# A change to a kernel

A Trainium2 kernel in raw Bass. Each change is traced through the code before it is run; then its result is given, and at the end why.

## The inputs

From the reference program:

~~~python
D_MODEL = 1024
BATCH = 1
SEQ = 512
DEPTH = 2
GRID_W = 64
CTX_LEN = 256
ROPE_BASE = 10000.0
Q_BLOCK = 128
EPS = 1e-6
MLA_HEADS = D_MODEL // 128
MLA_NOPE = 64
MLA_ROPE = 32
MLA_QK = MLA_NOPE + MLA_ROPE
MLA_V = 64
Q_LORA = 3 * D_MODEL // 8
KV_LORA = D_MODEL // 4
MLA_IN = Q_LORA + KV_LORA + MLA_ROPE
CONV_CH = D_MODEL // 2
CONV_K = 31
EVEN_IN = MLA_IN + 2 * CONV_CH
EVEN_OUT = MLA_HEADS * MLA_V + CONV_CH
RW_N = 64
RW_HEADS = D_MODEL // 128
RW_DIM = RW_HEADS * RW_N
DECAY_LORA = 64
ICLR_LORA = 64
GATE_LORA = 128
SHIFT_K = 3
RW_IN = 3 * RW_DIM + 2 * DECAY_LORA + 2 * ICLR_LORA + GATE_LORA
GN_EPS = 64e-5
NA_HEADS = D_MODEL // 128
NA_DIM = 64
WIN_H = 8
WIN_W = 16
NA_IN = 3 * NA_HEADS * NA_DIM
ODD_IN = RW_IN + NA_IN
ODD_OUT = RW_DIM + NA_HEADS * NA_DIM
N_EXPERTS = 16
D_EXPERT = D_MODEL
EC_FACTOR = 2
N_HEADS = 16
HEAD_DIM = D_MODEL // N_HEADS
HD = N_HEADS * HEAD_DIM
ROT_DIM = HEAD_DIM // 4
ROPE_THETA = 500000.0
N_KV_GROUPS = 2
CMP_LEN = 32
def setup_inputs(seed=0):
    out = dict(first_inputs(seed))
    for name, value in second_inputs(seed + 1).items():
        if name != "x":
            out[name + "_2"] = value
    return out
def setup_inputs(seed=0):
    import zlib
    import numpy as np
    out = dict(_drawn_inputs(seed))
    spreads = {}
    factors = {'norm1_g': 3.21,
     'mla_q_norm': 8.0,
     'mla_kv_norm': 7.194,
     'mla_q_g': 8.0,
     'mla_k_g': 8.0,
     'cv_dw_b': 5.405,
     'cv_ln_g': 4.174,
     'cv_ln_b': 8.0,
     'rw_w2': 4.635,
     'rw_k_k': 4.117,
     'rw_k_a': 3.308,
     'rw_r_k': 2.944,
     'rw_gn_g': 5.622,
     'rw_gn_b': 8.0,
     'na_q_g': 8.0,
     'na_k_g': 8.0,
     'na_rpb': 6.93,
     'a_norm_2': 4.938,
     'a_b_f_2': 2.942,
     'a_q_gain_2': 8.0,
     'a_k_gain_2': 7.623,
     'kv_norm_2': 8.0,
     'kc_pe_2': 8.0,
     'vc_pe_2': 63.198,
     'kc_gain_2': 8.0,
     'ks_gain_2': 8.0,
     'kw_gain_2': 8.0,
     'b_norm_2': 8.0,
     'b_b_gate_2': 49.39,
     'b_q_gain_2': 8.0,
     'f_norm_2': 2.744,
     'f_conv_b_2': 5.716}
    for name, (base, spread) in spreads.items():
        noise = np.random.default_rng([zlib.crc32(name.encode()), seed]).standard_normal(out[name].shape)
        drawn = base * np.exp(spread * noise) if base else spread * noise
        out[name] = __import__('jax').numpy.asarray(drawn.astype(out[name].dtype))
    for name, factor in factors.items():
        out[name] = (out[name] * factor).astype(out[name].dtype)
    return out
~~~

## The kernel

This version passes the check below. Parts that the changes do not touch are left out, as marked.

~~~python
from contextlib import ExitStack
import concourse.bass as bass
import numpy as np
from concourse import mybir
F32 = mybir.dt.float32
F32R = mybir.dt.float32r
I32 = mybir.dt.int32
ALU = mybir.AluOpType
ACT = mybir.ActivationFunctionType
AX_X = mybir.AxisListType.X
P = 128
D = 1024
# ... lines 13 to 15 left out
LT = SEQ // P
CT = CTX // P
NT = LT + CT
TOK = SEQ + CTX
EPS = 1e-6
NEG = -1e30
H8 = 8
# ... lines 23 to 25 left out
    turn = 0
# ... lines 27 to 36 left out
    def sb(self, name, shape, dt=F32):
        return self.ctx.enter_context(self.nc.sbuf_tensor(f"{name}_{Stage.turn}", shape, dt))
    def ps(self, name, shape, dt=F32):
        return self.ctx.enter_context(self.nc.psum_tensor(f"{name}_{Stage.turn}", shape, dt))
    def sem(self, name):
        s = self.nc.alloc_semaphore(f"{name}_{Stage.turn}", num=self.next)
        self.next += 1
        self.sems.append(s)
        return s
    def block(self):
        self.ctx.enter_context(ExitStack())
        return self.ctx.enter_context(self.nc.Block(no_gpsimd_drain=True))
# ... lines 49 to 54 left out
        self.eng, self.sem, self.n = eng, sem, 0
# ... lines 56 to 62 left out
        block = st.block()
        @block.sync
        def _(sp):
            for dst, src in pairs:
                sp.dma_start(dst, src).then_inc(landed, 16)
            if mod is not None:
                mod.load_first(sp)
            sp.wait_ge(landed, 16 * len(pairs))
        @block.scalar
        def _(act):
            for dst, src in ahead:
                act.dma_start(dst, src).then_inc(ahead_landed, 16)
def modulation(nc, cT, padded, select4, ada_w, ada_b, modT, ident, first=(), rest=()):
    W, HK, NL, G = 512, 2, 8, 32
    NCH, STEPS = 2, KD // HK
    PER = D // W
    pieces = [(n, g) for n in range(NCH) for g in range(STEPS)]
# ... lines 80 to 83 left out
        sums = st.sb("ada_sums", [P, 2, W])
        mod = st.sb("mod", [2, NCH * D])
        bias = st.sb("ada_bias", [2, NCH * D])
        ps = [st.ps(f"sums_ps{i}", [P, W]) for i in range(2)]
        pm = [st.ps(f"mod_ps{i}", [P, W]) for i in range(2)]
        pt = st.ps("modT_ps", [P, 2 * KD, 2])
        landed = [st.sem(f"ada_landed{i}") for i in range(NL)]
        bias_landed = st.sem("bias_landed")
# ... lines 92 to 98 left out
        summed = st.sem("chunk_summed")
        kept = st.sem("chunk_kept")
        turned = st.sem("mod_turned")
        block = st.block()
# ... lines 103 to 186 left out
        for i, src in enumerate(self.sources):
# ... lines 188 to 190 left out
    def __init__(self, nc, ctx, mods, groups, before, sums=None):
        self.nc, self.before, self.mods = nc, before, mods
        self.padded, self.select, self.ident = mods["padded"], mods["select"], mods["ident"]
        self.where = [(layer, c0 + 512 * i) for layer, c0 in groups for i in range(4)]
        self.groups = groups
        self.w = [w.rearrange("(g k p) n -> g p k n", p=P, k=2) for w in mods["w"]]
        self.b, self.rows = mods["b"], mods["rows"]
        self.ring = ctx.enter_context(nc.sbuf_tensor(f"ada_ring_{before}", [P, 4, 2, 512], F32))
        self.part = ctx.enter_context(nc.sbuf_tensor(f"ada_part_{before}", [P, 512], F32))[:, :]
        self.sums = ctx.enter_context(nc.sbuf_tensor(f"ada_rows_{before}", [2, 4, 512], F32))[:, :, :] \
# ... lines 201 to 203 left out
        self.bias_landed, self.used, self.sums_kept, self.summed, self.kept, self.stored = sems[4:]
# ... lines 205 to 209 left out
        layer, c0 = self.where[c]
# ... lines 211 to 216 left out
        for i, (layer, c0) in enumerate(self.groups):
# ... lines 218 to 226 left out
        done = self.before + c
        if done >= 2:
            pe.wait_ge(self.sums_kept, done - 1)
        acc = ps[c % 2]
# ... lines 231 to 239 left out
        done = self.before + c
# ... lines 241 to 245 left out
        pe_mm(out, self.select, self.part, start=True, stop=False)
        pe_mm(out, self.ident[r, r], self.sums[r, c % 4, :], start=False, stop=True).then_inc(self.summed, 1)
    def keep_partial(self, act, c, ps):
        done = self.before + c
# ... lines 250 to 270 left out
        layer, c0 = self.where[a]
# ... lines 272 to 277 left out
def norm_turn(nc, x, width, outT, segments, ident, keep=None, lowT=None, early=None, mod=None, chunks=(), first=False):
    K = width // P
    tiles = [t for s in segments for t in range(s[0], s[0] + s[1])]
    n = len(tiles)
    t0 = tiles[0]
    with Stage(nc) as st:
        junk = st.sb("squares", [P, width])
        xn = keep if keep is not None else st.sb("normed", [P, n, width])
        ss = st.sb("sum_squares", [P, n])
        rms = st.sb("mean_square", [P, n])
        rt = st.sb("root", [P, n])
        rs = st.sb("inverse_root", [P, n])
        ps = [st.ps(f"turn_ps{i}", [P, 512]) for i in range(4)]
# ... lines 291 to 294 left out
        normed = st.sem("normed")
        turned = st.sem("turned")
        kept = st.sem("kept")
# ... lines 298 to 300 left out
        part = st.sb("low_unshifted", [P, 4, 512]) if shifted else None
        units = [(first, count, gain, shift, k) for first, count, gain, shift in segments for k in range(K)]
        mod_ps = [st.ps(f"ada_ps{i}", [P, 512]) for i in range(4 if mod is not None else 0)]
        block = st.block()
# ... lines 305 to 376 left out
        def _(pool):
            for u, (first, count, gain, shift, k) in enumerate(units if shifted else ()):
                pool.wait_ge(kept, u + 1)
                nc.gpsimd.tensor_scalar(lowT[:, k, first * P:(first + count) * P], part[:, u % 4, 0:count * P],
                                        shift[:, k:k + 1], None, ALU.add).then_inc(low_ready, 1)
# ... lines 382 to 400 left out
def linear(nc, h, K, w, jobs, RING=3, whole=None, low_from=None, beside=(), mod=None, then=None, early=None):
# ... lines 402 to 404 left out
    pieces = [(job, a, min(a + PW, job[2])) for job in jobs for a in range(0, job[2], PW)]
# ... lines 406 to 411 left out
    before = [sum(len(units(p)) for p in pieces[:c]) for c in range(len(pieces) + 1)]
    with Stage(nc) as st:
        land = st.sb("w_landing", [P, RING, K, PW]) if early is None else early.land
        wh, wl = (st.sb(f"w_{n}", [P, RING, K, PW], F32R) for n in ("hi", "lo"))
        ps = [st.ps(f"lin_ps{i}", [P, 512]) for i in range(NB)]
# ... lines 417 to 423 left out
        summed = st.sem("summed")
        kept = st.sem("kept")
        chained = st.sem("chained")
        block = st.block()
# ... lines 428 to 438 left out
        def _(pool):
            for k in range(len(low_landed)):
                pool.dma_start(hl[:, k, :], low_from[:, k, :]).then_inc(low_landed[k], 16)
            for dst, src in beside:
                pool.dma_start(dst, src).then_inc(beside_done, 16)
            if beside:
                pool.wait_ge(beside_done, 16 * len(beside))
# ... lines 446 to 524 left out
def normed_linear(nc, x, segments, h, w, jobs, ident, heads=(), RING=3, beside=(), early=None, arrived=None):
# ... lines 526 to 528 left out
    pieces = [(job, a, min(a + PW, job[2])) for job in jobs for a in range(0, job[2], PW)]
    column = {t: (gain, shift) for first, count, gain, shift in segments for t in range(first, first + count)}
    tiles = sorted(column)
# ... lines 532 to 541 left out
    before = [sum(len(units(p)) for p in pieces[:c]) for c in range(len(pieces) + 1)]
    with Stage(nc) as st:
        junk = st.sb("squares", [P, D])
        xn = st.sb("normed", [P, 2, D])
        shifted = any(shift is not None for _, shift in column.values())
        part = st.sb("shifted", [P, 2, HK, P]) if shifted else None
# ... lines 548 to 551 left out
        hs, hr = (st.sb(f"head_{n}", [P, 2] + wide[1:]) if heads else None for n in ("sums", "roots"))
        rp = st.sb("rope_part", wide + [16]) if roped else None
        land = st.sb("w_landing", [P, RING, KD, PW]) if early is None else early.land
        wh, wl = (st.sb(f"w_{n}", [P, RING, KD, PW], F32R) for n in ("hi", "lo"))
        ps = [st.ps(f"lin_ps{i}", [P, 512]) for i in range(NB)]
# ... lines 557 to 560 left out
        normed, turned = st.sem("normed"), st.sem("turned")
        rows_hi, rows_split, moved = st.sem("rows_hi_ready"), st.sem("rows_split"), st.sem("rows_shifted")
        hi_ready, split = st.sem("w_hi_ready"), st.sem("w_split")
        summed, kept, chained = st.sem("summed"), st.sem("kept"), st.sem("chained")
        head_squared, head_mean, head_root = st.sem("head_squared"), st.sem("head_mean"), st.sem("head_root")
        head_normed, head_gained = st.sem("head_normed"), st.sem("head_gained")
        block = st.block()
        @block.sync
        def _(sp):
            for c, (job, a, b) in enumerate(pieces):
                if early is not None and c < RING:
                    continue
                if c >= RING:
                    sp.wait_ge(split, c - RING + 1)
                sp.dma_start(land[:, c % RING, :, 0:b - a], wv[:, :, job[1] + a:job[1] + b]).then_inc(landed[c % RING], 16)
# ... lines 576 to 823 left out
def linear_split(nc, hh, hl, w, jobs, early, RING=2):
# ... lines 825 to 829 left out
        wh, wl = (st.sb(f"w_{n}", [P, NP, HK, 512], F32R) for n in ("hi", "lo"))
        ps = [[st.ps(f"lin_ps{i}_{t}", [P, 512]) for t in range(B)] for i in range(2)]
# ... lines 832 to 834 left out
        summed = st.sem("rows_summed")
        kept = st.sem("rows_kept")
        chained = st.sem("chained")
        block = st.block()
        rows = [sum(len(j[2]) for j in jobs[:n]) for n in range(len(jobs) + 1)]
        @block.sync
        def _(sp):
            for c, ((c0, width, _, _), g) in enumerate(chunks):
                if c < NL:
                    continue
                sp.wait_ge(split, c - NL + 1)
                sp.dma_start(land[:, c % NL, :, 0:width], wv[g][:, :, c0:c0 + width]).then_inc(landed[c % NL], 16)
# ... lines 847 to 864 left out
        def _(act):
            for c, ((c0, width, _, _), g) in enumerate(chunks):
                act.wait_ge(landed[c % NL], 16 * (c // NL + 1))
                if c >= NP:
                    act.wait_ge(used, c - NP + 1)
                nc.scalar.activation(wh[:, c % NP, :, 0:width], land[:, c % NL, :, 0:width], ACT.Copy) \
                    .then_inc(hi_ready, 1)
# ... lines 872 to 893 left out
def head_norm(nc, z, tiles, heads, dim, gain, pre=None, rope=None, scale=1.0, mod=None, pieces=()):
# ... lines 895 to 898 left out
        rt = st.sb("root", [P, n, heads])
# ... lines 900 to 903 left out
        normed = st.sem("normed")
# ... lines 905 to 907 left out
        block = st.block()
        @block.sync
        def _(sp):
            if mod is not None:
                mod.sync(sp, pieces)
                mod.store(sp, pieces)
        @block.tensor
        def _(pe):
            if mod is not None:
                mod.tensor(pe, pieces, mod_ps)
        @block.gpsimd
        def _(pool):
            for i, t in enumerate(tiles):
                pool.wait_ge(normed, i + 1)
                nc.gpsimd.tensor_tensor(z[:, t], z[:, t], gain.unsqueeze(1).broadcast_to([P, heads, dim]), ALU.mult) \
                    .then_inc(gained, 1)
            pool.wait_ge(gained, n)
# ... lines 925 to 976 left out
def turn(nc, jobs, ident, split=False, rows=None, beside=(), early=None):
    with Stage(nc) as st:
        ps = [st.ps(f"turn_ps{i}", [P, 512]) for i in range(4)]
        turned = st.sem("turned")
        kept = st.sem("kept")
        hi_ready = st.sem("hi_ready")
        beside_landed = st.sem("beside_landed")
        block = st.block()
# ... lines 985 to 1007 left out
        def _(act):
            for u, (srcs, dst, _) in enumerate(jobs if split else ()):
                act.wait_ge(turned, u + 1)
                m, c = srcs[0].shape[1], sum(s.shape[0] for s in srcs)
                nc.scalar.activation(dst[0], ps[u % 4][0:m, 0:c], ACT.Copy).then_inc(hi_ready, 1)
# ... lines 1013 to 1025 left out
def turn_stacks(nc, jobs, ident, ahead=(), ahead_landed=None):
    with Stage(nc) as st:
        dup = [st.sb(f"twice{i}", [P, 4, 2, 64]) for i in range(4)]
        ps = [st.ps(f"stack_ps{i}", [P, 512]) for i in range(4)]
        doubled = st.sem("rows_doubled")
        turned = st.sem("turned")
        hi_ready = st.sem("hi_ready")
        kept = st.sem("kept")
        block = st.block()
        @block.sync
        def _(sp):
            for dst, src in ahead:
                sp.dma_start(dst, src).then_inc(ahead_landed, 16)
# ... lines 1039 to 1057 left out
        def _(act):
            for u, (src, hi, _) in enumerate(jobs):
                act.wait_ge(turned, u + 1)
                nc.scalar.activation(hi, ps[u % 4][:, 0:src.shape[1] * P], ACT.Copy).then_inc(hi_ready, 1)
        @block.vector
        def _(dve):
            for u, (src, hi, lo) in enumerate(jobs):
                c = src.shape[1] * P
                dve.wait_ge(hi_ready, u + 1)
                if lo is None:
                    nc.vector.tensor_tensor(hi[64:P], ps[u % 4][64:P, 0:c], hi[64:P].bitcast(F32), ALU.subtract) \
# ... lines 1069 to 1215 stand in the diff
        first.append(len(chunks))
        step = u[1] if u[1] <= 512 else u[1] // 2
        chunks += [(i, a, a + step) for a in range(0, u[1], step)]
    first.append(len(chunks))
    group_of = [g for g, group in enumerate(groups) for _ in range(len(group[1]) // 2)]
    couples_to = [sum(len(group[1]) // 2 for group in groups[:g + 1]) for g in range(len(groups))]
    with Stage(nc) as st:
        ps = [st.ps(f"score_ps{i}", [P, BANKS, 512]) for i in range(NS)]
        pt = [st.ps(f"probT_ps{i}", [P, 512]) for i in range(2)]
        po = [st.ps(f"out_ps{i}", [P, 512]) for i in range(2)]
        pr = st.sb("prob", [P, SB, KM]) if spare is None else spare
        pT = st.sb("probT", [P, ST, KM])
        mx = st.sb("negmax", [P, SM])
        mu = st.sb("unbiased_max", [P, SM])
        sm = st.sb("prob_sum", [P, SM])
        ri = st.sb("inverse_sum", [P, SM])
        one = st.sb("one", [P, 1])
        one_set = st.sem("one_set")
        scored = st.sem("scored")
        rest_maxed = st.sem("rest_max_ready")
        biased = st.sem("scores_biased")
        maxed = st.sem("max_ready")
        probs = st.sem("probs_ready")
        inv = st.sem("inverse_ready")
        normed = st.sem("probs_normed")
        turned = st.sem("probs_turned")
        tkept = st.sem("turned_kept")
# ... lines 1243 to 1248 stand in the diff
            if early is not None:
                early.load_first(sp)
        def score(i, a, b):
            return ps[i % NS][:, :, :].rearrange("p b n -> p (b n)")[:, a:b]
        @block.tensor
        def _(pe):
            def scores(i):
                if i >= NS:
                    pe.wait_ge(probs, i - NS + 1)
                for lhsT, rhs, a, b, start, stop in units[i][0]:
                    mm = nc.tensor.matmul(score(i, a, b), lhsT, rhs, start=start, stop=stop, skip_group_check=True)
                mm.then_inc(scored, 1)
            def turn_probs(i):
                pe.wait_ge(normed, i + 1)
# ... lines 1263 to 1269 left out
            def values(c):
# ... lines 1271 to 1273 left out
                last = c + 1 == couples_to[g]
                out = po[g % 2]
                if fresh:
                    if g >= 2:
                        pe.wait_ge(done, g - 1)
                    for lhsT, rhs in opening:
                        nc.tensor.matmul(out[:, 0:P], lhsT, rhs, start=True, stop=False, skip_group_check=True)
                pe.wait_ge(tkept, first[2 * c + 2])
                steps = units[2 * c][1] // P
                for j in range(steps):
                    for y in range(2):
                        i = 2 * c + y
                        mm = nc.tensor.matmul(out[64 * y:64 * y + 64, 0:P], units[i][2][j], pT[:, i % ST, j * P:(j + 1) * P],
                                              start=(fresh and not opening and j == 0), stop=(last and j == steps - 1),
                                              skip_group_check=True)
# ... lines 1289 to 1297 stand in the diff
            values(N // 2 - 1)
        @block.scalar
        def _(act):
            def copy(i):
                if i >= ST:
                    act.wait_ge(summed, (i - ST) // 2 + 1)
                for k in range(first[i], first[i + 1]):
                    _, a, b = chunks[k]
                    act.wait_ge(turned, k + 1)
                    nc.scalar.activation(pT[:, i % ST, a:b], pt[k % 2][:, 0:b - a], ACT.Copy).then_inc(tkept, 1)
            def exponential(i):
                n, m = units[i][1], i % SM
                act.wait_ge(maxed, i + 1)
                if i >= SB:
                    act.wait_ge(turned, first[i - SB + 1])
                if i >= SM:
                    act.wait_ge(inv, i - SM + 1)
                nc.scalar.activation(pr[:, i % SB, 0:n], score(i, 0, n), ACT.Exp, bias=mx[:, m:m + 1], scale=1.0,
                                     accum_out=sm[:, m:m + 1]).then_inc(probs, 1)
            for i in range(AHEAD):
                exponential(i)
            for i in range(N):
# ... lines 1320 to 1325 stand in the diff
            pool.wait_ge(one_set, 1)
            for i, u in enumerate(units):
                p = pr[:, i % SB, 0:u[1]]
# ... lines 1329 to 1334 stand in the diff
                n, m, bias = units[i][1], i % SM, units[i][3]
                dve.wait_ge(scored, i + 1)
                if i >= SM:
                    dve.wait_ge(probs, i - SM + 1)
                if bias is None:
                    nc.vector.reduce_max(mx[:, m:m + 1], score(i, 0, n), AX_X, negate=True).then_inc(maxed, 1)
                    return
                nb = bias.shape[1]
                nc.vector.reduce_max(mu[:, m:m + 1], score(i, nb, n), AX_X).then_inc(rest_maxed, 1)
                dve.wait_ge(rest_maxed, i + 1)
                nc.vector.tensor_tensor_reduce(score(i, 0, nb), score(i, 0, nb), bias, 1.0, mu[:, m:m + 1],
                                               ALU.add, ALU.max, mx[:, m:m + 1]).then_inc(biased, 1)
# ... lines 1347 to 1354 left out
            def keep(g):
                to = groups[g][2]
                dve.wait_ge(summed, couples_to[g])
                if len(to) == 1:
                    nc.vector.tensor_copy(to[0], po[g % 2][:, 0:P]).then_inc(done, 1)
                    return
                nc.vector.tensor_copy(to[0], po[g % 2][:, 0:P]).then_inc(hi_kept, 1)
                dve.wait_ge(hi_kept, g + 1)
                nc.vector.tensor_tensor(to[1], po[g % 2][:, 0:P], to[0].bitcast(F32), ALU.subtract).then_inc(done, 1)
            if bias_landed is not None:
                dve.wait_ge(bias_landed, 16)
            kept = 0
            for i in range(N):
# ... lines 1368 to 1373 stand in the diff
            inverse(N - 1)
            for g in range(kept, len(groups)):
                keep(g)
def vector_steps(nc, steps):
    with Stage(nc) as st:
        chained = st.sem("chained")
        block = st.block()
        @block.vector
        def _(dve):
            steps(Chain(dve, chained))
def conv_sequences(pad):
    return [(0, SEQ, 0), (SEQ, CTX, SEQ + 2 * pad)]
def glu_padded(nc, a, gate, hp, pad):
    with Stage(nc) as st:
        sig = st.sem("sigmoid_ready")
        cleared = st.sem("cleared")
        block = st.block()
        @block.scalar
        def _(act):
            nc.scalar.activation(gate, gate, ACT.Sigmoid).then_inc(sig, 1)
        @block.vector
        def _(dve):
            nc.vector.memset(hp, 0.0).then_inc(cleared, 1)
            dve.wait_ge(cleared, 1)
            dve.wait_ge(sig, 1)
# ... lines 1399 to 1472 stand in the diff
    CR = 2 * CTX // N_EXP if nt > LT else 0
    return LR, CR, [(0, LT, 0, LR)] + ([(LT, CT, LR, LR + CR)] if CR else [])
def modulated_gains(nc, g, modT, part, gm, plus=0.0):
    with Stage(nc) as st:
        block = st.block()
        @block.vector
        def _(dve):
            for row in range(2):
                nc.vector.scalar_tensor_tensor(out=gm[:, row, :], in0=modT[:, part, :, row], scalar=plus, in1=g,
                                               op0=ALU.add, op1=ALU.mult)
class RowGains:
    def __init__(self, nc, ctx, d, i, rows, mod_dram):
        self.nc, self.rows = nc, rows
        self.shared = ctx.enter_context(nc.sbuf_tensor(f"gains_then_rows_{Stage.turn}", [P, 4, D], F32))
        self.hid = ctx.enter_context(nc.sbuf_tensor(f"gain_then_hidden_{Stage.turn}", [P, D], F32))
# ... lines 1488 to 1496 left out
def mixture(nc, d, i, x, nt, mod_dram, cst, gains, arrived, landed, loaded):
# ... lines 1498 to 1500 left out
    R = LR + CR
    NS = 2 if CR else 1
    rows_of = [0] * LT + [1] * (nt - LT)
    E = N_EXP
    HK, QK = KD // 2, KD // 4
    LW, CW = D // 2, D // 4
# ... lines 1507 to 1512 left out
    NL = len(landed)
# ... lines 1514 to 1553 left out
        def scores(t):
            return misc[t % 2][0:E, t // 2 * P:(t // 2 + 1) * P]
# ... lines 1556 to 1869 left out
def even_layer(nc, d, x, modT, gates, cst, mod_dram, ahead, next_loads):
    ident = cst["ident"]
    seg = lambda g: [(0, LT, g, None), (LT, CT, g, None)]
    with ExitStack() as ctx:
        def sb(name, shape, c=ctx):
            return c.enter_context(nc.sbuf_tensor(name, shape, F32))
# ... lines 1876 to 1878 left out
        with ExitStack() as c1:
# ... lines 1880 to 1884 left out
            with ExitStack() as c2:
                A = sb("conv_a", [P, 4, TOK], c2)
                G = sb("conv_gate", [P, 4, TOK], c2)
                with nc.sbuf_tensor("h1T_0", [P, KD, TOK], F32R) as hT:
# ... lines 1889 to 1898 left out
                hp = catT[:, :, :].rearrange("p k t -> p (k t)")[:, 0:4 * (TOK + 4 * pad)] \
                    .rearrange("p (c t) -> p c t", c=4)
                glu_padded(nc, A[:, :, :], G[:, :, :], hp, pad)
            V = sb("kv_0", [P, NT, H8, 128], c1)
            Z = sb("qk_0", [P, NT, H8, DQ], c1)
            free = 4 * (TOK + 4 * pad)
            mod = ahead(c1, [(0, 2 * D), (0, 4 * D), (1, 0)], 0,
                        catT[:, :, :].rearrange("p k t -> p (k t)")[:, free:free + 2048].rearrange("p (c n) -> p c n", c=4))
            zr = Z[:, :, :, :].rearrange("p t h d -> p t (h d)")
            vr = V[:, :, :, :].rearrange("p t h d -> p t (h d)")
            def keepZ(z):
                return lambda ps, chain, t, a, b: nc.vector.tensor_copy(z[:, t, a:b], ps)
            with ExitStack() as c2:
# ... lines 1912 to 1918 left out
                norm_turn(nc, U[:, :, QL:QL + KVL], KVL, ckv[0], seg(cst["kv_norm"]), ident, lowT=ckv[1], early=ukv,
                          mod=mod, chunks=range(2, 4))
                linear(nc, cq, 3, d["mla_w_uq"], [("tok", 0, 768, tiles, keepZ(zr))], early=uq)
                linear(nc, ckv, 2, d["mla_w_ukv"], [("tok", 0, D, tiles, keepZ(vr))], early=ukv)
            qT = sb("qT_0", [DQ, H8, TOK], c1)
            kT = sb("kT_0", [DQ, H8, TOK], c1)
            rope = (list(range(LT)), 64, 2, 8, cst["rope_cos"], cst["rope_sin"])
# ... lines 1926 to 1932 stand in the diff
                last = nc.vector.tensor_copy(Z[:, :, :, 0:64].rearrange("p t h d -> p (t h) d"),
                                             V[:, :, :, 0:64].rearrange("p t h d -> p (t h) d"))
                for t in tiles:
                    last = nc.vector.tensor_copy(Z[:, t, :, 64:DQ], U[:, t, QL + KVL:].unsqueeze(1)
                                                 .broadcast_to([P, H8, RD]))
# ... lines 1938 to 1961 stand in the diff
        return gains
def add_gated(nc, inT, K, w, x, tiles, gate, beside, then):
    n = inT.shape[2]
    with nc.sbuf_tensor(f"gated_{Stage.turn}", [P, 2, 256], F32) as tmp, \
            nc.sbuf_tensor(f"mixedT_hi_{Stage.turn}", [P, K, n], F32R) as hh, \
            nc.sbuf_tensor(f"mixedT_lo_{Stage.turn}", [P, K, n], F32R) as hl:
        turns = [0]
# ... lines 1969 to 1986 left out
        def _(sp):
            sp.dma_start(out.rearrange("o (t p) d -> p (o t) d", p=P), x[:, 0:n, :]).then_inc(stored, 16)
            sp.wait_ge(stored, 16)
RC = P
NCHUNK = TOK // RC
LEVELS = 7
RW = 512
DECAY = float(np.exp(-0.5))
def wkv_direction(nc, back, LW, CC, AD, U, kk, V, Y, S, em, etm, mid, spare, spare2, cst):
# ... lines 1996 to 2005 left out
    B = RC // 2
# ... lines 2007 to 2423 left out
        def _(pe):
            for u, (q, j, (a, b)) in enumerate(units):
                if u >= 4:
                    pe.wait_ge(kept, u - 3)
                nc.tensor.matmul(ps[u % 4][:, 0:b - a], (w2, a2)[q][p0:p0 + 64, j * P:(j + 1) * P],
                                 T[p0:p0 + 64, q, a:b], start=True, stop=True).then_inc(summed, 1)
# ... lines 2430 to 2548 left out
        def _(act):
            act.wait_ge(var, 1)
            nc.scalar.activation(va[:, :], va[:, :], ACT.Sqrt).then_inc(root, 1)
            mod.scalar(act, chunks, mod_ps)
# ... lines 2553 to 2601 left out
        def sb(name, shape, c=ctx):
            return c.enter_context(nc.sbuf_tensor(name, shape, F32))
# ... lines 2604 to 2717 left out
        def _(act):
            act.wait_ge(absed, 1)
            nc.scalar.activation(ex[:, :], ab[:, :], ACT.Exp, scale=-1.0).then_inc(exped, 1)
            act.wait_ge(exped, 1)
            nc.scalar.activation(ex[:, :], ex[:, :], ACT.Ln, bias=1.0).then_inc(logged, 1)
# ... lines 2723 to 2747 left out
        def sb(name, shape, c=ctx):
            return c.enter_context(nc.sbuf_tensor(name, shape, F32))
# ... lines 2750 to 2782 left out
        def unit(h, t):
            n = (t + 1) * P
            more = [(sel[:, h:h + 1].broadcast_to([P, P]), negs[:, 0:n], 0, n, False, False)]
            return causal_unit(qs, kh, kl, h, h, t, lambda i: V[:, i, h * 64:(h + 1) * 64], more, None, identR[:, :],
                               causalR[:, :])
# ... lines 2788 to 2824 left out
        def _(sp):
            for c in range(NL, CHUNKS):
                sp.wait_ge(split, c - NL + 1)
                sp.dma_start(land[:, c % NL, :], source(c)).then_inc(landed[c % NL], 16)
# ... lines 2829 to 2951 left out
        def _(act):
            act.wait_ge(ready, 1)
            nc.scalar.activation(cos, b[:, :, :], ACT.Sin)
            nc.scalar.activation(sin, a[:, :, :], ACT.Sin).then_inc(looked, 1)
# ... lines 2956 to 3019 left out
        def _(act):
            act.wait_ge(summed, 1)
            act.wait_ge(zeroed, 1)
            nc.scalar.activation(hid[:, :, :, :, 0:NCMP].rearrange("p s k g n -> p (s k g) n"),
                                 ps[:, :, :, :].rearrange("p s k (g n) -> p (s k g) n", g=2),
                                 ACT.Gelu_apprx_tanh).then_inc(act_done, 1)
# ... lines 3026 to 3104 left out
        def _(act):
            act.wait_ge(biased, 1)
            nc.scalar.activation(gt, gt, ACT.Sigmoid).then_inc(gated, 1)
            act.wait_ge(gated, 1)
        @block.vector
        def _(dve):
            nc.vector.tensor_tensor(gt, gt, bias.unsqueeze(1).broadcast_to(list(gt.shape)), ALU.add).then_inc(biased, 1)
            for dst, src in copies:
                nc.vector.tensor_copy(dst, src)
# ... lines 3114 to 3117 left out
        def sb(name, shape, c=ctx):
            return c.enter_context(nc.sbuf_tensor(name, shape, F32))
# ... lines 3120 to 3189 left out
        def unit(branch, kh, kl, V, h, t):
            g = h // 8
            return causal_unit(qs, kh, kl, g, h, t, lambda i: V[:, i, g * 64:(g + 1) * 64], [],
                               gt[:, t, 16 * branch + h:16 * branch + h + 1], identR[:, :], causalR[:, :])
# ... lines 3194 to 3200 left out
        def sb(name, shape, dt=F32):
            return ctx.enter_context(nc.sbuf_tensor(name, shape, dt))
# ... lines 3203 to 3328 left out
~~~

## The check

Each version is built for the chip and then run in the instruction-level simulator with its race detector on. The run must end, and the outputs must be finite and agree with the reference within bounds. A version can fail by a data race, a semaphore race, a deadlock, NaN or inf, wrong values, a read of memory that it has not written, or a refusal by the build. The simulator fills memory that was never written with NaN and refuses most reads of bytes that still belong to an earlier tile.

## Change 1, to the kernel above

~~~diff
--- before.py
+++ after.py
@@ -1069,147 +1069,14 @@
                         .then_inc(kept, 1)
                 else:
                     nc.vector.tensor_tensor(lo, ps[u % 4][:, 0:c], hi.bitcast(F32), ALU.subtract).then_inc(kept, 1)
-def attention(nc, units, ident, scale, dv=64, beside=(), gate=None):
-    KM = max(u[1] for u in units)
-    BANKS = (KM + 511) // 512
-    SB, SM = 2, 4
-    LOOK = 2 if BANKS == 1 else 1
-    with Stage(nc) as st:
-        ps = [[st.ps(f"score_ps{i}_{b}", [P, 512]) for b in range(BANKS)] if BANKS == 1 else
-              [st.ps(f"score_ps{i}", [P, BANKS, 512])] for i in range(LOOK + 1)]
-        pt = st.ps("probT_ps", [P, BANKS, 512])
-        po = [st.ps(f"out_ps{i}", [P, 512]) for i in range(2)]
-        pr = st.sb("prob", [P, SB, KM])
-        pT = st.sb("probT", [P, SB, KM])
-        mx = st.sb("negmax", [P, SM])
-        mu = st.sb("unbiased_max", [P, SM])
-        sm = st.sb("prob_sum", [P, SM])
-        ri = st.sb("inverse_sum", [P, SM])
-        rg = st.sb("gated_inverse", [P, SM])
-        scored = st.sem("scored")
-        maxed = st.sem("max_ready")
-        probs = st.sem("probs_ready")
-        turned = st.sem("probs_turned")
-        tkept = st.sem("turned_kept")
-        summed = st.sem("values_summed")
-        inv = st.sem("inverse_ready")
-        inv_gated = st.sem("inverse_gated")
-        done = st.sem("unit_done")
-        scaled = st.sem("max_scaled")
-        rest_maxed = st.sem("rest_max_ready")
-        other = st.sem("other_steps")
-        block = st.block()
-        def score(i, a, b):
-            t = ps[i % (LOOK + 1)][0]
-            return t[:, a:b] if BANKS == 1 else t[:, :, :].rearrange("p b n -> p (b n)")[:, a:b]
-        def tps(a, b):
-            return pt[:, :, :].rearrange("p b n -> p (b n)")[:, a:b]
-        def steps(u):
-            return [(j * P, (j + 1) * P) for j in range(u[1] // P)]
-        @block.tensor
-        def _(pe):
-            def scores(i):
-                if i > LOOK:
-                    pe.wait_ge(probs, i - LOOK)
-                for lhsT, rhs, a, b, start, stop in units[i][0]:
-                    mm = nc.tensor.matmul(score(i, a, b), lhsT, rhs, start=start, stop=stop, skip_group_check=True)
-                mm.then_inc(scored, 1)
-            def values(i):
-                u = units[i]
-                pe.wait_ge(probs, i + 1)
-                if i >= 1:
-                    pe.wait_ge(tkept, i)
-                for a, b in steps(u):
-                    mm = nc.tensor.transpose(tps(a, b), pr[:, i % SB, a:b], ident)
-                mm.then_inc(turned, 1)
-            def out(i):
-                u = units[i]
-                pe.wait_ge(tkept, i + 1)
-                if i >= 2:
-                    pe.wait_ge(done, i - 1)
-                for j, (a, b) in enumerate(steps(u)):
-                    mm = nc.tensor.matmul(po[i % 2][:, 0:dv], pT[:, i % SB, a:b], u[2][j],
-                                          start=(j == 0), stop=(j == len(steps(u)) - 1))
-                mm.then_inc(summed, 1)
-            for i in range(LOOK):
-                scores(i)
-            for i in range(len(units)):
-                if i + LOOK < len(units):
-                    scores(i + LOOK)
-                values(i)
-                if i >= 1:
-                    out(i - 1)
-            out(len(units) - 1)
-        @block.vector
-        def _(dve):
-            def finish(i):
-                u, m = units[i], i % SM
-                dve.wait_ge(probs, i + 1)
-                nc.vector.reciprocal(ri[:, m:m + 1], sm[:, m:m + 1]).then_inc(inv, 1)
-                if gate is not None:
-                    dve.wait_ge(inv, i + 1)
-                    nc.vector.tensor_tensor(rg[:, m:m + 1], ri[:, m:m + 1], gate(i), ALU.mult).then_inc(inv_gated, 1)
-                    dve.wait_ge(summed, i + 1)
-                    dve.wait_ge(inv_gated, i + 1)
-                    nc.vector.scalar_tensor_tensor(out=u[3], in0=po[i % 2][:, 0:dv], scalar=rg[:, m:m + 1], in1=u[3],
-                                                   op0=ALU.mult, op1=ALU.add).then_inc(done, 1)
-                    return
-                dve.wait_ge(summed, i + 1)
-                dve.wait_ge(inv, i + 1)
-                nc.vector.tensor_scalar(u[3], po[i % 2][:, 0:dv], ri[:, m:m + 1], None, ALU.mult).then_inc(done, 1)
-            def maximum(i):
-                u, m = units[i], i % SM
-                dve.wait_ge(scored, i + 1)
-                if i >= SM:
-                    dve.wait_ge(probs, i - SM + 1)
-                if len(u) > 4:
-                    bias = u[4]
-                    nb = bias.shape[1]
-                    nc.vector.reduce_max(mu[:, m:m + 1], score(i, nb, u[1]), AX_X).then_inc(rest_maxed, 1)
-                    dve.wait_ge(rest_maxed, i + 1)
-                    nc.vector.tensor_tensor_reduce(score(i, 0, nb), score(i, 0, nb), bias, 1.0, mu[:, m:m + 1],
-                                                   ALU.add, ALU.max, mx[:, m:m + 1]).then_inc(maxed, 1)
-                else:
-                    nc.vector.reduce_max(mx[:, m:m + 1], score(i, 0, u[1]), AX_X).then_inc(maxed, 1)
-                dve.wait_ge(maxed, i + 1)
-                nc.vector.tensor_scalar(mx[:, m:m + 1], mx[:, m:m + 1], -scale, None, ALU.mult).then_inc(scaled, 1)
-            for i in range(len(units)):
-                maximum(i)
-                if i > LOOK:
-                    finish(i - LOOK - 1)
-                for step in beside[i * len(beside) // len(units):(i + 1) * len(beside) // len(units)]:
-                    step(dve, other)
-            for i in range(len(units) - LOOK - 1, len(units)):
-                finish(i)
-        @block.scalar
-        def _(act):
-            def copy(i):
-                n = units[i][1]
-                act.wait_ge(turned, i + 1)
-                if i >= 2:
-                    act.wait_ge(summed, i - 1)
-                nc.scalar.activation(pT[:, i % SB, 0:n], tps(0, n), ACT.Copy).then_inc(tkept, 1)
-            def exponential(i):
-                u, m = units[i], i % SM
-                act.wait_ge(scaled, i + 1)
-                if i >= 2:
-                    act.wait_ge(turned, i - 1)
-                if i >= SM:
-                    act.wait_ge(inv, i - SM + 1)
-                nc.scalar.activation(pr[:, i % SB, 0:u[1]], score(i, 0, u[1]), ACT.Exp, bias=mx[:, m:m + 1],
-                                     scale=scale, accum_out=sm[:, m:m + 1]).then_inc(probs, 1)
-            exponential(0)
-            for i in range(len(units)):
-                if i + 1 < len(units):
-                    exponential(i + 1)
-                copy(i)
-def paired_attention(nc, groups, ident, early=None, spare=None, bias_landed=None):
+def paired_attention(nc, groups, ident, early=None, spare=None, bias_landed=None, beside=None):
     units = [u for g in groups for u in g[1]]
     N = len(units)
     KM = max(u[1] for u in units)
     BANKS = (KM + 511) // 512
     NS = 4 if BANKS == 1 else 2
-    AHEAD = 2 if BANKS == 1 else 1
+    AHEAD = 2
+    BEHIND = 0 if BANKS == 1 else 1
     SB, ST, SM = 4, 4, 8
     chunks, first = [], []
     for i, u in enumerate(units):
@@ -1243,6 +1110,13 @@
         summed = st.sem("values_summed")
         hi_kept = st.sem("hi_kept")
         done = st.sem("group_done")
+        conv, products, pool_conv = st.sem("taps_added"), st.sem("tap_products"), st.sem("pool_taps_added")
+        keys = [0]
+        for u in units:
+            keys.append(keys[-1] + u[1])
+        def taps(which, i):
+            steps = beside[which] if beside is not None else []
+            return steps[len(steps) * keys[i] // keys[N]:len(steps) * keys[i + 1] // keys[N]]
         block = st.block()
         @block.sync
         def _(sp):
@@ -1289,9 +1163,12 @@
                 mm.then_inc(summed, 1)
             for i in range(NS):
                 scores(i)
-            for i in range(N):
-                if i + NS < N:
-                    scores(i + NS)
+            for n in range(N + BEHIND):
+                if n + NS < N:
+                    scores(n + NS)
+                i = n - BEHIND
+                if i < 0:
+                    continue
                 turn_probs(i)
                 if i % 2 == 0 and i:
                     values(i // 2 - 1)
@@ -1320,6 +1197,8 @@
                 if i + AHEAD < N:
                     exponential(i + AHEAD)
                 copy(i)
+                for step in taps(1, i):
+                    step(act, products, pool_conv)
         @block.gpsimd
         def _(pool):
             nc.gpsimd.memset(one[:, :], 1.0).then_inc(one_set, 1)
@@ -1329,6 +1208,14 @@
                 pool.wait_ge(inv, i + 1)
                 gate = one[:, :] if u[4] is None else u[4]
                 nc.gpsimd.tensor_scalar(p, p, ri[:, i % SM:i % SM + 1], gate, ALU.mult, ALU.mult).then_inc(normed, 1)
+                if i >= 2:
+                    for step in taps(2, i - 2):
+                        step(pool, pool_conv, products)
+            for i in range(max(0, N - 2), N):
+                for step in taps(2, i):
+                    step(pool, pool_conv, products)
+            if beside is not None:
+                pool.wait_ge(pool_conv, len(beside[2]))
         @block.vector
         def _(dve):
             def maximum(i):
@@ -1368,6 +1255,8 @@
                 maximum(i)
                 if i:
                     inverse(i - 1)
+                for step in taps(0, i):
+                    step(dve, conv)
                 if kept < len(groups) and i >= 2 * couples_to[kept] + LAG:
                     keep(kept)
                     kept += 1
@@ -1399,74 +1288,115 @@
             for t0, n, c0 in conv_sequences(pad):
                 nc.vector.tensor_tensor(hp[:, :, c0 + pad:c0 + pad + n], a[:, :, t0:t0 + n], gate[:, :, t0:t0 + n],
                                         ALU.mult)
-def depthwise_steps(nc, hp, w, bias, acc):
-    CK, CC = w.shape[2], hp.shape[1]
-    sums = [(c, s) for c in range(CC) for s in conv_sequences(CK // 2)]
+def depthwise_steps(nc, parts, hp, w, bias, acc):
+    CK = w.shape[2]
+    sequences = conv_sequences(CK // 2)
+    sums = [(c, sequences[i]) for c, i in parts]
     def step(j, i, c, t0, n, c0):
-        def run(dve, conv):
-            src = hp[:, c, c0 + j:c0 + j + n]
+        def run(queue, conv):
+            src = hp[c][:, c0 + j:c0 + j + n]
             to = acc[:, c, t0:t0 + n]
             if j == 0:
                 ins = nc.vector.tensor_scalar(to, src, w[:, c, 0:1], bias[:, c:c + 1], ALU.mult, ALU.add)
             else:
-                dve.wait_ge(conv, len(sums) * (j - 1) + i + 1)
+                queue.wait_ge(conv, len(sums) * (j - 1) + i + 1)
                 ins = nc.vector.scalar_tensor_tensor(out=to, in0=src, scalar=w[:, c, j:j + 1], in1=to,
                                                      op0=ALU.mult, op1=ALU.add)
             ins.then_inc(conv, 1)
         return run
     return [step(j, i, c, *s) for j in range(CK) for i, (c, s) in enumerate(sums)]
-def layer_norm_rows(nc, x, tiles, width):
-    n = len(tiles)
+def split_steps(nc, parts, hp, w, bias, acc, slots):
+    CK = w.shape[2]
+    sequences = conv_sequences(CK // 2)
+    sums = [(c, sequences[i]) for c, i in parts]
+    n_sums, NS = len(sums), len(slots)
+    def product(k, j, c, t0, n, c0):
+        def run(act, products, added):
+            src = hp[c][:, c0 + j:c0 + j + n]
+            if j == 0:
+                ins = nc.scalar.activation(acc[:, c, t0:t0 + n], src, ACT.Identity, scale=w[:, c, 0:1], bias=bias[:, c:c + 1])
+            else:
+                if k >= NS + n_sums:
+                    act.wait_ge(added, k - NS + 1)
+                ins = nc.scalar.activation(slots[k % NS][:, 0:n], src, ACT.Copy, scale=w[:, c, j:j + 1])
+            ins.then_inc(products, 1)
+        return run
+    def addition(k, j, c, t0, n):
+        def run(pool, added, products):
+            pool.wait_ge(products, k + 1)
+            if j == 0:
+                pool.sem_inc(added, 1)
+                return
+            pool.wait_ge(added, k - n_sums + 1)
+            to = acc[:, c, t0:t0 + n]
+            nc.gpsimd.tensor_tensor(to, to, slots[k % NS][:, 0:n], ALU.add).then_inc(added, 1)
+        return run
+    every = [(j, c, s) for j in range(CK) for c, s in sums]
+    return ([product(k, j, c, *s) for k, (j, c, s) in enumerate(every)],
+            [addition(k, j, c, s[0], s[1]) for k, (j, c, s) in enumerate(every)])
+def conv_norm(nc, acc, outT, gain, bias, ident, copy):
+    W = 4 * P
     with Stage(nc) as st:
-        stats = st.sb("stats", [P, n, 6])
-        mv = st.sb("mean_var", [P, n, 2])
-        rt = st.sb("root", [P, n])
+        stats = st.sb("stats", [P, NT, 6])
+        mv = st.sb("mean_var", [P, NT, 2])
+        rt = st.sb("root", [P, NT])
+        xn = st.sb("normed", [P, 3, W])
+        rows = [st.ps(f"rows_ps{t}", [P, W]) for t in range(NT)]
+        cols = [st.ps(f"columns_ps{i}", [P, 4, P]) for i in range(2)]
+        moved = st.sem("rows_moved")
+        turned = st.sem("rows_turned")
         var_ready = st.sem("var_ready")
         root_ready = st.sem("root_ready")
+        normed = st.sem("normed")
+        back = st.sem("columns_turned")
+        kept = st.sem("kept")
         chained = st.sem("chained")
         block = st.block()
+        @block.gpsimd
+        def _(pool):
+            nc.gpsimd.tensor_copy(*copy).then_inc(moved, 1)
+            pool.wait_ge(moved, 1)
+        @block.tensor
+        def _(pe):
+            for t in range(NT):
+                for c in range(4):
+                    mm = nc.tensor.transpose(rows[t][:, c * P:(c + 1) * P], acc[:, c, t * P:(t + 1) * P], ident)
+                mm.then_inc(turned, 1)
+            for t in range(NT):
+                pe.wait_ge(normed, t + 1)
+                if t >= 2:
+                    pe.wait_ge(kept, t - 1)
+                for k in range(4):
+                    mm = nc.tensor.transpose(cols[t % 2][:, k, :], xn[:, t % 3, k * P:(k + 1) * P], ident)
+                mm.then_inc(back, 1)
         @block.scalar
         def _(act):
             act.wait_ge(var_ready, 1)
             nc.scalar.activation(rt[:, :], rt[:, :], ACT.Sqrt).then_inc(root_ready, 1)
+            for t in range(NT):
+                act.wait_ge(back, t + 1)
+                for k in range(4):
+                    ins = nc.scalar.activation(outT[:, k, t * P:(t + 1) * P], cols[t % 2][:, k, :], ACT.Silu,
+                                               bias=bias[:, k:k + 1], scale=gain[:, k:k + 1])
+                ins.then_inc(kept, 1)
         @block.vector
         def _(dve):
             chain = Chain(dve, chained)
-            for i, t in enumerate(tiles):
-                last = nc.vector.bn_stats(stats[:, i, :], x[:, t, 0:width])
+            for t in range(NT):
+                dve.wait_ge(turned, t + 1)
+                last = nc.vector.bn_stats(stats[:, t, :], rows[t][:, :])
             chain(last)
-            for i in range(n):
-                last = nc.vector.bn_aggr(mv[:, i, :], stats[:, i, :])
+            for t in range(NT):
+                last = nc.vector.bn_aggr(mv[:, t, :], stats[:, t, :])
             chain(last)
             nc.vector.tensor_scalar(rt[:, :], mv[:, :, 1], EPS, None, ALU.add).then_inc(var_ready, 1)
             dve.wait_ge(root_ready, 1)
             chain(nc.vector.reciprocal(rt[:, :], rt[:, :]))
-            for i, t in enumerate(tiles):
-                nc.vector.tensor_scalar(x[:, t, 0:width], x[:, t, 0:width], mv[:, i, 0:1], rt[:, i:i + 1],
-                                        ALU.subtract, ALU.mult)
-def silu_turn(nc, x, tiles, width, outT, gain, bias, ident):
-    K = width // P
-    groups = [tiles[i:i + 4] for i in range(0, len(tiles), 4)]
-    with Stage(nc) as st:
-        ps = [st.ps(f"turn_ps{i}", [P, 512]) for i in range(4)]
-        turned = st.sem("turned")
-        kept = st.sem("kept")
-        block = st.block()
-        jobs = [(k, g) for g in groups for k in range(K)]
-        @block.tensor
-        def _(pe):
-            for u, (k, g) in enumerate(jobs):
-                if u >= 4:
-                    pe.wait_ge(kept, u - 3)
-                for j, t in enumerate(g):
-                    mm = nc.tensor.transpose(ps[u % 4][:, j * P:(j + 1) * P], x[:, t, k * P:(k + 1) * P], ident)
-                mm.then_inc(turned, 1)
-        @block.scalar
-        def _(act):
-            for u, (k, g) in enumerate(jobs):
-                act.wait_ge(turned, u + 1)
-                nc.scalar.activation(outT[:, k, g[0] * P:(g[-1] + 1) * P], ps[u % 4][:, 0:len(g) * P], ACT.Silu,
-                                     bias=bias[:, k:k + 1], scale=gain[:, k:k + 1]).then_inc(kept, 1)
+            for t in range(NT):
+                if t >= 3:
+                    dve.wait_ge(back, t - 2)
+                nc.vector.tensor_scalar(xn[:, t % 3, :], rows[t][:, :], mv[:, t, 0:1], rt[:, t:t + 1],
+                                        ALU.subtract, ALU.mult).then_inc(normed, 1)
 N_EXP = 16
 def expert_rows(nt):
     LR = 2 * SEQ // N_EXP
@@ -1926,7 +1856,7 @@
             def turned(dst):
                 return [([Z[:, t, h, :] for t in ts], dst[:, h, ts[0] * P:(ts[-1] + 1) * P], None)
                         for h in range(H8) for ts in (range(LT), range(LT, NT))]
-            head_norm(nc, Z, tiles, H8, DQ, cst["q_g"], rope=rope, mod=mod, pieces=range(4, 8))
+            head_norm(nc, Z, tiles, H8, DQ, cst["q_g"], rope=rope, scale=DQ ** -0.5, mod=mod, pieces=range(4, 8))
             turn(nc, turned(qT), ident, rows=(mod.stored, 32),
                  beside=[(gates[:, row, :], mod_dram[row, 2 * D:3 * D].partition_broadcast(P)) for row in range(2)])
             def assemble(chain):
@@ -1938,24 +1868,27 @@
                 chain(last)
             head_norm(nc, Z, tiles, H8, DQ, cst["k_g"], pre=assemble, rope=rope, mod=mod, pieces=range(8, 12))
             turn(nc, turned(kT), ident, rows=(mod.stored, 64), beside=next_loads)
-            O = zr[:, :, 0:512]
-            units = []
-            for h in range(H8):
-                for t in range(NT):
-                    lo, hi = (0, NT) if t < LT else (LT, NT)
-                    q = qT[:, h, t * P:(t + 1) * P]
-                    n = (hi - lo) * P
-                    mms = [(q, kT[:, h, lo * P + a:lo * P + min(a + 512, n)], a, min(a + 512, n), True, True)
-                           for a in range(0, n, 512)]
-                    units.append((mms, n, [V[:, j, h, 64:128] for j in range(lo, hi)], O[:, t, h * 64:(h + 1) * 64]))
+            O = Z[:, :, :, :].rearrange("p t h d -> p (t h d)")[:, 0:4 * TOK].rearrange("p (k t) -> p k t", k=4)
             acc = U[:, :, :].rearrange("p t m -> p (t m)")[:, 0:4 * TOK].rearrange("p (c t) -> p c t", c=4)
-            attention(nc, units, ident, DQ ** -0.5, beside=depthwise_steps(nc, hp, cst["cv_w"], cst["cv_b"], acc))
-            cr = vr[:, :, 0:CONV]
-            turn(nc, [([acc[:, c, t * P:(t + 1) * P] for c in range(4)], cr[:, t, :], None) for t in tiles], ident)
-            layer_norm_rows(nc, cr, tiles, CONV)
-            silu_turn(nc, cr, tiles, CONV, catT[:, 4:8, :], cst["cv_g"], cst["cv_lb"], ident)
-            turn(nc, [([O[:, t, k * P:(k + 1) * P] for t in ts], catT[:, k, ts[0] * P:(ts[-1] + 1) * P], None)
-                      for ts in (range(LT), range(LT, NT)) for k in range(4)], ident)
+            hpc = [hp[:, c, :] for c in range(4)]
+            def unit(h, t):
+                lo, hi = (0, NT) if t < LT else (LT, NT)
+                q = qT[:, h, t * P:(t + 1) * P]
+                n = (hi - lo) * P
+                mms = [(q, kT[:, h, lo * P + a:lo * P + min(a + 512, n)], a, min(a + 512, n), True, True)
+                       for a in range(0, n, 512)]
+                return mms, n, [V[:, j, h, 64:128] for j in range(lo, hi)], None, None
+            on_pool = [(3, 0), (3, 1), (2, 1)]
+            on_dve = [(c, i) for c in range(4) for i in range(2) if (c, i) not in on_pool]
+            free = [(Z[:, :, :, :].rearrange("p t h d -> p (t h d)"), 4 * TOK, 3), (U[:, :, :].rearrange("p t m -> p (t m)"), 4 * TOK, 1),
+                    (mod.ring[:, :, :, :].rearrange("p g k n -> p (g k n)"), 4 * TOK, 2), (mod.part, 0, 1)]
+            slots = [b[:, a + 512 * i:a + 512 * i + 512] for b, a, n in free for i in range(n)]
+            conv = (hpc, cst["cv_w"], cst["cv_b"], acc)
+            beside = (depthwise_steps(nc, on_dve, *conv), *split_steps(nc, on_pool, *conv, slots))
+            spare = free[2][0][:, 0:4 * TOK].rearrange("p (i n) -> p i n", i=4)
+            paired_attention(nc, [([], [unit(2 * k, t), unit(2 * k + 1, t)], (O[:, k, t * P:(t + 1) * P],))
+                                  for k in range(4) for t in tiles], ident, spare=spare, beside=beside)
+            conv_norm(nc, acc, catT[:, 4:8, :], cst["cv_g"], cst["cv_lb"], ident, (catT[:, 0:4, :], O))
         gains = RowGains(nc, ctx, d, 0, 2, mod_dram)
         add_gated(nc, catT, KD, d["ev_w_out"], x, list(range(NT)), lambda t: gates[:, 0 if t < LT else 1, :], gains.loads,
                   gains.combine)
~~~

### Trace

1. Hunks in order.
- `attention` is removed. `paired_attention` gains `beside`, `AHEAD = 2` always, and `BEHIND = 1` when `BANKS` is 2.
- Three semaphores (`conv`, `products`, `pool_conv`), a `keys` table and `taps` are added.
- The PE loop runs `N + BEHIND` trips. ACT, Pool and DVE get tap steps, and Pool a final wait.
- `depthwise_steps` takes `parts`; `split_steps` is new. `layer_norm_rows` and `silu_turn` give way to `conv_norm` (6+2 banks, `xn` of 3 slots).
- `even_layer`: the scale moves to `head_norm`. `O` is channel-major in Z, the slots lie in Z, U, `mod.ring` and `mod.part`, and `spare` is in the ring.

2. Space. `KM` = 768, `BANKS` = 2, `NS` = 2: scores 4 banks, `pt` 2, `po` 2, total 8. `conv_norm` has six `rows` of 512 fp32 and two `cols` of 4·128 fp32, also 8. In SBUF, `pT` is 4·768 floats where the removed `pr` and `pT` were 2·768 each, the same total. `pr` is borrowed, and `xn` is 6 KiB in its own stage. Growth is small.

3. Do the borrowed bytes overlap? Z holds 6·8·96 = 4608 floats: O takes 0..3072, three slots 3072..4608. For U the row is QL+KVL+RD = 384+256+32 = 672, so 4032 floats: `acc` 0..3072, slot 3072..3584. The ring holds 4·2·512 = 4096: `spare` 0..3072 viewed as 4×768, matching `SB` = 4 and `KM`, and two slots 3072..4096. `mod.part` is exactly 512. The seven slots are disjoint.

4. Are those buffers still in use? `ahead` gets three groups, so `self.where` has 12 pieces; `pieces=range(8, 12)` is the last range, and the next `turn` gets `rows=(mod.stored, 64)`. Z was last read by that `turn` into kT, U by `assemble`. These precede the attention block. The inner lines of `mod` and `turn` are left out, but no later mod call is printed for this object.

5. Start of the attention loops. PE: scores(0), scores(1); n=0: scores(2) waits `probs` ≥ 1, then `i < 0` continues; n=1: scores(3) waits `probs` ≥ 2, turn_probs(0). ACT: exp(0), exp(1), exp(2), copy(0). exp(2) needs scores(2), which needs only exp(0). copy(0) needs turn_probs(0), behind scores(3), which needs exp(1). Both are earlier on ACT, so no cycle.

6. Middle trip. copy(i) needs turn_probs(i) at n=i+1, after scores(i+3) which waits `probs` ≥ i+2, i.e. exp(i+1); ACT has already done exp(i+2). exp(i+2) needs scores(i+2) at n=i, before turn_probs(i-1), plus `turned` ≥ `first[i-1]`, units through i-2, handled at n=i-1. With AHEAD = 2 and no BEHIND, scores(i+2) would still be on trip i, ahead of turn_probs(i), so that order would not cycle either. Last trip n=48 has i=47, then values(23). Every unit is turned once.

7. Does `keep` block DVE? values(c) is at i=2c+2 and needs `normed` 2c+3 (DVE trip 2c+3), `probs` 2c+4 (maximum(2c+3), the same trip) and copy(2c+1), which follows exp(2c+3). `keep` comes at trip 2(c+1)+LAG, enough for LAG ≥ 1. The definition of `LAG` is left out. The one-bank form already has AHEAD = 2 and the same need for trip 2c+3, and the requirement does not grow here.

8. Slot protocol. Three sums per tap, 31 taps: 93 products. k=0..2 write `acc` directly; Pool waits `products` ≥ k+1 and increments `pool_conv` by `sem_inc`. k=3: `slots[3]`, Pool waits `products` ≥ 4, `pool_conv` ≥ 1. k=7,8,9 use slots 0,1,2, which nothing used before. k=10 reuses slot 3 and waits `added` ≥ 4, i.e. addition 3. k=92 waits `added` ≥ 86: addition 85, slot 85%7 = 1 = 92%7. Right.

9. Can `sem_inc` run ahead of engine increments and confuse the count? It is a sequencer action, and such an increment does not wait for engine work. All three come before the first `tensor_tensor` on `pool_conv`, and each follows the wait for ACT's product. So values 1..3 are always those three. Later increments are engine-attached on one FIFO queue. Addition k waits `added` ≥ k-2, which covers addition k-3 on the same `acc` strip.

10. Can ACT and Pool lock? Product k in `taps(1, i)` needs addition k-7, located in `taps(2, i)` or earlier. Pool reaches `taps(2, i)` after normalising unit i+2, needing inverse(i+2) and `probs` ≥ i+3; ACT has issued exp(i+2) already. DVE trip i+3 does maximum(i+3), whose scores(i+3) sit at n=i+1 and need exp(i+1). Conversely copy(i) needs Pool to normalise unit i, behind `taps(2, i-3)`, whose products ACT issued three trips earlier. A `keep` before that inverse needs 2g+1 ≤ i+1-LAG, copies that are done. A 768-key unit brings 93·768/28672 ≈ 2.5 products, so the seven slots have slack. Tail: Pool adds 46 and 47 after normalising, then waits `pool_conv` ≥ 93, which also serves the block without a Pool drain.

11. Accumulator split. Pool gets (3,0), (3,1), (2,1); DVE the other five; (2,0) covers tokens 0..512 and (2,1) 512..768, disjoint. DVE waits 5(j-1)+i+1 on `conv`, exactly its own previous tap. All engines only read `hp`, which lies in catT 0..3312; O goes to Z, so nothing overwrites it in this block.

12. Operands. ACT `Copy` and `Identity` with per-partition scale is what ScalarE allows (pointer scale and bias). Pool touches only SBUF, slots, `acc` and `pr` among it. A unit tuple is (mms, n, V list, None, None): bias `u[3]`, gate `u[4]`. The bias-free branch uses `negate=True`, and Exp has scale 1.0, matched by `scale=DQ ** -0.5` on q. `to` has length 1, so `keep` copies po's 128 rows, heads 2k and 2k+1, into `O[:, k, ...]`. That equals the old transposed layout for catT rows k.

13. PSUM in `values`: y=0 writes partitions 0..63, y=1 64..127, different quadrants; each starts at j=0 since `opening` is empty. Group g waits `done` ≥ g-1 before reusing its bank. scores(i) rewrites its pair after exp(i-2).

14. `conv_norm`. `turned` ≥ t+1 precedes `bn_stats`. Four fp32 transposes per bank do not accumulate. xn slot 0 is rewritten at t=3 after `back` ≥ 1; cols 0 at t=2 after `kept` ≥ 1; t=5 waits `back` ≥ 3 and `kept` ≥ 4. DVE reads `rows` banks while PE writes `cols` banks; ACT reads cols[t%2] while PE fills the other. The square root is guarded by `var_ready` and `root_ready`, the reciprocal by `chain`. Pool's copy writes catT 0..3072 and ACT 3072..6144; `hp` is finished. Gain and bias act per channel inside Silu, as before.

15. Other callers of `paired_attention`: `beside=None` makes `taps` slice an empty list, and one-bank use keeps AHEAD 2 and BEHIND 0. Whether a hidden line still calls `attention` or `layer_norm_rows` cannot be seen.

16. Weighing: no fault found. The riskiest new access is ACT rewriting a product slot that Pool may still read, closed by `act.wait_ge(added, k - NS + 1)`. The residual risk is in hidden `LAG`, hidden callers and the builder's view of `sem_inc`. The forecast is a pass.

Verdict before the run: it passes the check (chance of passing: 82 in 100).

### Result

The version passed the check. It also gave the right result on a Trainium2 chip.

## Why change 1 passed

A near version failed with a data race:

~~~text
RaceCondition: Single-core race (core 0)
READ(mixedT) without proper synchronization with prior op WRITE(mixedT) which is Pool instruction #158, but this READ is only synchronized with Pool instructions through #157.
Prior Instruction I-5407 :  PL TensorCopy out=[dt.float32@mixedT_set:[[6144, 128], [1, 3072]]] in=[dt.float32@qk_0_set:[[4608, 128], [1, 3072]]] 
Current Instruction I-6199 : ACT Activation out=[dt.float32r@mixedT_hi_14_set:[[6144, 128], [768, 8], [1, 128]]] in=[dt.float32@mixedT_set:[[6144, 128], [768, 8], [1, 128]], 0, 1, 0] func=ActivationFunctionType.Copy  update:S[rows_hi_ready_15]++1
~~~

From that version to this one:

~~~diff
--- before.py
+++ after.py
@@ -1344,4 +1344,5 @@
         rows = [st.ps(f"rows_ps{t}", [P, W]) for t in range(NT)]
         cols = [st.ps(f"columns_ps{i}", [P, 4, P]) for i in range(2)]
+        moved = st.sem("rows_moved")
         turned = st.sem("rows_turned")
         var_ready = st.sem("var_ready")
@@ -1354,5 +1355,6 @@
         @block.gpsimd
         def _(pool):
-            nc.gpsimd.tensor_copy(*copy)
+            nc.gpsimd.tensor_copy(*copy).then_inc(moved, 1)
+            pool.wait_ge(moved, 1)
         @block.tensor
         def _(pe):
~~~

The weakest place is the end of `conv_norm`. There `nc.gpsimd.tensor_copy(*copy)` moves 3072 floats per partition from `O` into `catT[:, 0:4, :]`. Nothing inside that block reads them. The reader comes in a later stage.

In the near version the copy carried no increment. The message shows the result. The write of `mixedT` from `qk_0` is Pool instruction #158. The ACT `Copy` into `mixedT_hi_14`, which reads all 8 chunks, is ordered only with Pool instructions through #157. The block could therefore end on Pool with its last compute instruction unfinished. Every block is opened with `nc.Block(no_gpsimd_drain=True)`, so likely no drain covers it.

Two lines close this: `.then_inc(moved, 1)` on the copy, with `moved` allocated in the stage, and `pool.wait_ge(moved, 1)` after it. The Trainium skill's page "PSUM — Partial Sum Buffer" states the rule: an increment attached to an engine instruction fires on completion, while a sequencer instruction waits only for earlier dispatch. Pool therefore reaches the block's end only after the copy has landed. The attention block does the same for the Pool taps with `pool.wait_ge(pool_conv, len(beside[2]))`. The near version was not run on a chip.

The trace in hindsight. The outcome was right, but the decisive line was never weighed. Step 14 says "Pool's copy writes catT 0..3072 and ACT 3072..6144", which settles overlap inside the block but not the later read of those bytes. It never mentions `moved`. Step 10 saw the same need for the taps, noting that the wait "also serves the block without a Pool drain". Step 16 named slot reuse as the riskiest access instead.

Steps 4, 7, 10 and 15 rest in part on left-out lines: the other mod calls, `LAG`, and hidden callers. The result settles those doubts for this build and this input, as well as the builder's view of `sem_inc`.

To carry over. When a change adds a Pool instruction whose result is read only after the block, and the block is opened with `no_gpsimd_drain=True`, check that Pool passes a wait that covers the instruction, or an explicit drain, before the block ends, or that the reader itself waits for it.
